# A change to a kernel

A Trainium2 kernel in Tile. Each change is traced through the code before it is run; then its result is given, and at the end why.

## The inputs

From the reference program:

~~~python
D_MODEL = 1024
BATCH = 1
SEQ = 2048
DEPTH = 1
DEC_BATCH = 8
DEC_SEQ = 16
PAST_LEN = 512
CHUNK = 64
M_HEADS = 4
M_HEAD_DIM = 128
M_WIDTH = M_HEADS * M_HEAD_DIM
A_Q_HEADS = 8
A_KV_HEADS = 2
A_HEAD_DIM = 64
A_GROUP = A_Q_HEADS // A_KV_HEADS
A_WIDTH = A_Q_HEADS * A_HEAD_DIM
KV_WIDTH = A_KV_HEADS * A_HEAD_DIM
MIX_WIDTH = M_WIDTH + A_WIDTH
IN_WIDTH = 4 * M_WIDTH + 2 * M_HEADS + A_WIDTH + 2 * KV_WIDTH
WINDOW = 128
WIN_CHUNKS = WINDOW // CHUNK
ROPE_THETA = 10000.0
D_FF = 2816
UP_WIDTH = 2 * D_FF
CONV_W = 3
LN_EPS = 1e-5
DEEPNORM_ALPHA = (2 * DEPTH) ** 0.25
DEEPNORM_BETA = (8 * DEPTH) ** -0.25
kernel_name = 'hybrid_mlstm_swa_convffn_stream_step'
_drawn_inputs = setup_inputs
def setup_inputs(seed: int = 0) -> dict:
    key = jax.random.key(seed)
    ks = jax.random.split(key, 24)
    def nrm(k, shape, scale):
        return jax.random.normal(k, shape, jnp.float32) * scale
    return {
        'x_prompt': nrm(ks[0], (BATCH, SEQ, D_MODEL), 1.0),
        'x_sample': nrm(ks[1], (DEC_BATCH, DEC_SEQ, D_MODEL), 1.0),
        'state_mlstm_C': nrm(ks[2], (DEPTH, DEC_BATCH, M_HEADS, M_HEAD_DIM, M_HEAD_DIM), 0.3),
        'state_mlstm_n': nrm(ks[3], (DEPTH, DEC_BATCH, M_HEADS, M_HEAD_DIM), 0.3),
        'state_mlstm_m': nrm(ks[4], (DEPTH, DEC_BATCH, M_HEADS), 1.0),
        'cache_swa_k': nrm(ks[5], (DEPTH, DEC_BATCH, WINDOW, A_KV_HEADS, A_HEAD_DIM), 1.0),
        'cache_swa_v': nrm(ks[6], (DEPTH, DEC_BATCH, WINDOW, A_KV_HEADS, A_HEAD_DIM), 1.0),
        'state_conv': nrm(ks[7], (DEPTH, DEC_BATCH, CONV_W - 1, UP_WIDTH), 1.0),
        'w_in': nrm(ks[8], (DEPTH, D_MODEL, IN_WIDTH), D_MODEL ** -0.5),
        'b_igate': nrm(ks[9], (DEPTH, M_HEADS), 0.1),
        'b_fgate': jnp.linspace(3.0, 6.0, M_HEADS, dtype=jnp.float32)[None, :] + nrm(ks[10], (DEPTH, M_HEADS), 0.1),
        'g_mlstm_norm': 1.0 + nrm(ks[11], (DEPTH, M_WIDTH), 0.02),
        'attn_sinks': nrm(ks[12], (DEPTH, A_Q_HEADS), 0.5),
        'w_out': nrm(ks[13], (DEPTH, MIX_WIDTH, D_MODEL), MIX_WIDTH ** -0.5 * DEEPNORM_BETA),
        'ln1_g': 1.0 + nrm(ks[14], (DEPTH, D_MODEL), 0.02),
        'ln1_b': nrm(ks[15], (DEPTH, D_MODEL), 0.02),
        'w_up': nrm(ks[16], (DEPTH, D_MODEL, UP_WIDTH), D_MODEL ** -0.5),
        'w_conv': nrm(ks[17], (DEPTH, CONV_W, UP_WIDTH), CONV_W ** -0.5),
        'b_conv': nrm(ks[18], (DEPTH, UP_WIDTH), 0.02),
        'w_down': nrm(ks[19], (DEPTH, D_FF, D_MODEL), D_FF ** -0.5 * DEEPNORM_BETA),
        'ln2_g': 1.0 + nrm(ks[20], (DEPTH, D_MODEL), 0.02),
        'ln2_b': nrm(ks[21], (DEPTH, D_MODEL), 0.02),
    }
def setup_inputs(seed=0):
    import zlib
    import numpy as np
    out = dict(_drawn_inputs(seed))
    spreads = {}
    factors = {'g_mlstm_norm': 21.665,
     'attn_sinks': 200.0,
     'ln1_g': 2.758,
     'ln1_b': 2.75,
     'b_conv': 6.948,
     'ln2_g': 25.864,
     'ln2_b': 24.016,
     'cache_swa_k': 6.852,
     'cache_swa_v': 5.457}
    for name, (base, spread) in spreads.items():
        noise = np.random.default_rng([zlib.crc32(name.encode()), seed]).standard_normal(out[name].shape)
        drawn = base * np.exp(spread * noise) if base else spread * noise
        out[name] = __import__('jax').numpy.asarray(drawn.astype(out[name].dtype))
    for name, factor in factors.items():
        out[name] = (out[name] * factor).astype(out[name].dtype)
    return out
~~~

## The kernel

This version passes the check below. Parts that the changes do not touch are left out, as marked.

~~~python
from contextlib import ExitStack, nullcontext
import numpy as np
import concourse.bass as bass
import concourse.tile as tile
from concourse import mybir
F32 = mybir.dt.float32
F32R = mybir.dt.float32r
AF = mybir.ActivationFunctionType
ALU = mybir.AluOpType
AX = mybir.AxisListType
P = 128
D = 1024
KD = D // P
SEQ = 2048
DB = 8
DS = 16
NPT = SEQ // P
NT = NPT + 1
TOK = NT * P
MH = 4
FF = 2816
NFF = FF // P
NUP = 2 * NFF
EPS = 1e-5
ALPHA = 2.0 ** 0.25
KSCALE = float(np.float32(128.0 ** -0.5))
NEG = -1e30
RING = 3
NBANKS = 5
HOLDS = {"pm": 6500, "pgr": 4000, "pnum": 5000, "ppo": 6500}
WB = 4
IBLOCKS = [[0, 1, 2, 3, 16], [4, 5, 6, 7], [8, 9, 10, 11], [12, 13, 14, 15]]
OBLOCKS = [[16, 0, 1], [2, 3, 4, 5], [6, 7, 8, 9], [10, 11, 12, 13], [14, 15]]
NG = 5
# ... lines 35 to 41 stand in the diff
DORDER = (1, 2, 4, 6, 5, 3, 7)
DLAST = (1, 2, 4, 6, 5, 7, 3)
DUNITS = [range(k, min(k + 2, NK2)) for k in range(0, NK2, 2)]
def _consts():
    c = {}
    c["ident"] = np.eye(P, dtype=np.float32)
    l = np.arange(P)
    c["mcau"] = np.where(l[:, None] <= l[None, :], 0.0, NEG).astype(np.float32)
    c["mblk"] = np.where((l[:, None] <= l[None, :]) & (l[:, None] // DS == l[None, :] // DS), 0.0, NEG).astype(np.float32)
    ch = l[:, None] // 64
    kc = l[None, :] // 64
    own = np.where(kc <= ch, 0.0, NEG)
    prev = np.where(kc >= ch, 0.0, NEG)
    c["mswa"] = np.concatenate([own, prev, own], 1).astype(np.float32)
    half = 32
    inv = (np.float32(10000.0) ** (-np.arange(half, dtype=np.float32) / np.float32(half))).astype(np.float32)
    pos = np.concatenate([np.arange(SEQ), 512 + np.tile(np.arange(DS), DB)]).astype(np.float32)
    ang = (pos[:, None] * inv[None, :]).astype(np.float32)
    rp = np.stack([np.cos(ang), -np.sin(ang), np.sin(ang)], 1).astype(np.float32)
    c["rope"] = rp.reshape(NT, P, 3, half).transpose(1, 0, 2, 3)
    sel = np.zeros((36, MH), np.float32)
    for h in range(MH):
        sel[h, h] = sel[32 + h, h] = -1.0
    c["sel"] = sel
    segs = np.ones((MH, P), np.float32)
    segs[:, ::DS] = 0.0
    rst = np.zeros((MH, P), np.float32)
    rst[:, ::DS] = -3e38
    c["seg"] = np.stack([np.zeros((MH, P), np.float32), segs, rst], 1)
    return c
def _layout(i):
    f = lambda n: np.asarray(i[n], dtype=np.float32)
    a = dict(_consts())
    x = np.concatenate([f("x_prompt")[0], f("x_sample").reshape(P, D)], 0)
    a["x"] = x.reshape(NT, P, D)
    a["xq"] = x[:SEQ].reshape(4, 2, HT, 2, 4, P).transpose(0, 3, 1, 5, 4, 2)
    a["xs"] = x[SEQ:].reshape(P, KD, P).transpose(2, 1, 0)
    w = f("w_in")[0]
    qa = w[:, 2056:2568].reshape(D, 2, 4, 64).transpose(0, 2, 1, 3).reshape(D, 512)
    qk = [np.concatenate([w[:, c:c + HT], w[:, 512 + c:512 + c + HT]], 1) for c in (0, HT)]
    wi = np.stack([*qk, qa, w[:, 1536:2048], w[:, 1024:1536]], 0)
    a["wi"] = wi.reshape(NG, 2, 4, P, 2, HT).transpose(0, 4, 1, 3, 2, 5)
    w4 = np.concatenate([w[:, 2052:2056], w[:, 2048:2052], w[:, 2568:2824]], 1)
    a["wg"] = w4.reshape(4, 2, P, 264).transpose(0, 2, 1, 3)
    wo = f("w_out")[0]
    wa = wo[512:].reshape(2, 4, 64, D).transpose(1, 0, 2, 3).reshape(512, D)
    wo = np.concatenate([wo[:512], wa], 0)
    a["wo"] = wo.reshape(4, 2, P, 2, 512).transpose(3, 0, 2, 1, 4)
    a["wup"] = f("w_up")[0].reshape(KD, P, NUP, P).transpose(2, 1, 0, 3)
    a["wdn"] = f("w_down")[0].reshape(NFF, P, D)
    a["cw"] = np.concatenate([f("w_conv")[0].reshape(3, NUP, P), f("b_conv")[0].reshape(1, NUP, P)], 0).transpose(2, 1, 0)
    a["sconv"] = f("state_conv")[0].reshape(DB, 2, NUP, P).transpose(3, 2, 0, 1)
    a["kcT"] = f("cache_swa_k")[0].reshape(DB, P, P).transpose(2, 0, 1)
    a["vc"] = f("cache_swa_v")[0].reshape(DB, P, P).transpose(1, 0, 2)
    c0 = f("state_mlstm_C")[0].transpose(2, 1, 0, 3)
    n0 = f("state_mlstm_n")[0].transpose(2, 1, 0)[..., None]
    a["cn0"] = np.concatenate([c0, n0], -1)
    a["m0"] = f("state_mlstm_m")[0].T
    gb = np.concatenate([f("b_fgate")[0], f("b_igate")[0]])
    a["gb"] = np.broadcast_to(gb, (P, 8))
    a["gm"] = f("g_mlstm_norm").reshape(MH, P).T
    sk = f("attn_sinks")[0].reshape(2, 4)
    a["sink"] = np.broadcast_to(sk.reshape(8), (P, 8))
    a["sinkx"] = np.repeat(sk.reshape(8), DS).reshape(P, 1)
    for n in ("ln1_g", "ln1_b", "ln2_g", "ln2_b"):
        a[n] = f(n)
    return {n: np.ascontiguousarray(v, dtype=np.float32) for n, v in a.items()}
OUTS = {
    "y": (NT, P, D),
    "cn_p": (P, MH, 129), "m_p": (MH, 1), "kv_p": (P, 256), "conv_p": (P, NUP, 2),
    "cn_s": (P, MH, DB, 129), "m_s": (MH, DB), "kv_s": (P, 256), "conv_s": (P, NUP, DB, 2),
}
def _results(r):
    C = np.ascontiguousarray
    y = r["y"].reshape(TOK, D)
    cp, cs = r["cn_p"], r["cn_s"]
    return (
        C(y[:SEQ].reshape(1, SEQ, D)), C(y[SEQ:].reshape(DB, DS, D)),
        C(cp[:, :, :128].transpose(1, 0, 2)[None, None]), C(cp[:, :, 128].T[None, None]),
        C(r["m_p"].reshape(1, 1, MH)),
        C(r["kv_p"][:, :128].reshape(1, 1, P, 2, 64)), C(r["kv_p"][:, 128:].reshape(1, 1, P, 2, 64)),
        C(r["conv_p"].transpose(2, 1, 0).reshape(1, 1, 2, 2 * FF)),
        C(cs[:, :, :, :128].transpose(2, 1, 0, 3)[None]), C(cs[:, :, :, 128].transpose(2, 1, 0)[None]),
        C(r["m_s"].T[None]),
        C(r["kv_s"][:, :128].reshape(1, DB, DS, 2, 64)), C(r["kv_s"][:, 128:].reshape(1, DB, DS, 2, 64)),
        C(r["conv_s"].transpose(2, 3, 1, 0).reshape(1, DB, 2, 2 * FF)),
# ... lines 128 to 162 left out
class Prog:
    def __init__(self, tc, a):
        self.tc, self.nc, self.a = tc, tc.nc, a
    def pool(self, name, bufs=1, space=None, **kw):
# ... lines 167 to 169 left out
    def split(self, hi, lo, src):
        nc = self.nc
        nc.scalar.copy(hi, src)
# ... lines 173 to 178 left out
    def run(self):
        PS = bass.MemoryType.PSUM
        nb = len(OBLOCKS)
        with ExitStack() as es:
# ... lines 183 to 206 left out
            for b in range(nb - 1):
# ... lines 208 to 215 left out
            dense = self.o_block(nb - 1)
# ... lines 217 to 234 left out
            self.f2, f2cm = enter("f2sb")
            self.f3, f3cm = enter("f3sb")
# ... lines 237 to 239 left out
            self.f2, f2cm = enter("dsb")
# ... lines 241 to 243 left out
    def setup(self):
# ... lines 245 to 258 left out
        self.zw = [dp.tile([4, P, 1024], F32, name=f"zw{j}") for j in range(NFF)]
        self.zc = [dp.tile([P, 2, len(FBLOCKS[0]) * P], F32, name=f"zc{j}") for j in range(NFF)]
        self.zM = [dp.tile([1, MH, P + 1], F32, name=f"zM{i}") for i in range(2)]
        self.zt = dp.tile([2, NK2, P, D], F32, name="zt")
        self.zf = [dp.tile([NFF, P, len(b) * P], F32, name=f"zf{i}") for i, b in enumerate(FBLOCKS)]
# ... lines 264 to 273 left out
    def i_begin(self):
        self.ib = [self.dps.tile([P, 512], F32, name="dps", tag="dps") for _ in range(3)]
        it = []
        nb = len(IBLOCKS)
        for b in range(nb):
# ... lines 279 to 283 left out
            for g in range(NG):
# ... lines 285 to 290 left out
                elif g + 1 < NG:
# ... lines 292 to 296 left out
            if b + 1 < nb:
# ... lines 298 to 300 left out
        for i in it:
            if i[0] == "p":
                uq.append(i)
            elif ("g", i[3], 0) not in uq:
# ... lines 305 to 308 left out
        self.us = self.ur = 0
# ... lines 310 to 319 left out
    def half(self, shape):
        n = self.halves[0]
        self.halves[0] += 1
        if self.extra is not None:
            e = (n - self.extra) % (2 * WB + 2)
            if e < 2:
                return self.wx.tile(shape, F32R, name="w", tag="wex", bufs=2)
        self.turn = 1 - self.turn
        return self.wp.tile(shape, F32R, name="w", tag=("wlo", "whi")[self.turn], bufs=WB)
# ... lines 329 to 343 left out
    def next_raw(self):
# ... lines 345 to 352 left out
        if u[0] == "p":
# ... lines 354 to 368 left out
            elif self.kept(u):
# ... lines 370 to 374 left out
        elif u[0] == "g":
# ... lines 376 to 381 left out
    def next_split(self):
        V = self.nc.vector
        if self.us >= self.ur:
            return False
        u = self.uq[self.us]
# ... lines 387 to 389 left out
        self.us += 1
        if u[0] == "g":
            e = self.raw_of.pop(u)
            w = self.half([P, 2, 2, 264])
# ... lines 394 to 397 left out
        hi, lo = self.half([P, 1024]), self.half([P, 1024])
# ... lines 399 to 401 left out
        elif u[0] == "p" and u[1] == 0:
# ... lines 403 to 410 left out
    def split_first(self, g, s, hi, lo):
        nc, V = self.nc, self.nc.vector
# ... lines 413 to 421 left out
        elif s == 6:
# ... lines 423 to 439 left out
        elif s in (3, 5, 4):
# ... lines 441 to 449 left out
    def x_steps(self, b, *steps):
        nc, V = self.nc, self.nc.vector
        r = lambda q: self.xr[b, q]
        for s in steps:
# ... lines 454 to 457 left out
            elif s == "t2":
                V.tensor_add(self.xt[0], self.xt[0], r(1))
            elif s == "t4":
                V.tensor_sub(r(4), r(3), self.xt[0])
                self.xt[1] = True
            elif s == "t1":
                V.tensor_sub(r(2), r(2), r(1))
            else:
# ... lines 466 to 468 left out
                for i in range(n):
                    k = slice(i * 4 // n, (i + 1) * 4 // n)
                    nc.scalar.copy(h[:, k], x[:, k])
                    V.tensor_sub(l[:, k], x[:, k], h[:, k].bitcast(F32))
    def x_single(self, *steps):
        nc, V = self.nc, self.nc.vector
        raw = self.single_raw
        for i in steps:
# ... lines 477 to 480 left out
            nc.scalar.copy(t[:, 0], src)
# ... lines 482 to 488 left out
    def i_dense(self):
        nc, a = self.nc, self.a
        nb = len(IBLOCKS)
# ... lines 492 to 520 left out
        after = None
        for item in self.items:
# ... lines 523 to 530 left out
            if item[0] == "t":
# ... lines 532 to 539 left out
                if ti == 1:
                    if b + 1 < nb:
# ... lines 542 to 545 left out
                elif ti == 3 and b or ti == 4:
# ... lines 547 to 565 left out
            if g == last and b + 1 < nb:
# ... lines 567 to 574 left out
            if g == last and b + 1 == nb and s in (7, 5, 2, 3):
# ... lines 576 to 578 left out
            if b >= nb // 2 and g < last:
# ... lines 580 to 584 left out
        self.logs_of(nb - 1)
# ... lines 586 to 624 left out
    def i_keys(self, b, ti, ps):
# ... lines 626 to 628 left out
        nc.scalar.copy(kv, ps[:, 8:264])
        nc.scalar.copy(self.gates[b][:, ti, :], ps[:, :8])
# ... lines 631 to 642 left out
    def i_out(self, b, g, i, j, src):
        nc = self.nc
        ev = src if i else self.zev()
        if g == 3:
            nc.scalar.activation(ev, src, AF.Tanh, scale=0.5)
            nc.vector.tensor_scalar_add(ev, ev, 1.0)
        elif not i:
            nc.scalar.copy(ev, src)
# ... lines 651 to 653 left out
    def i_after(self, b, g, s):
        nc, V = self.nc, self.nc.vector
        A, B, C = self.ib
        copy = lambda d, x: nc.scalar.activation(d, x, AF.Copy, scale=KSCALE) if g < 2 else nc.scalar.copy(d, x)
        def add(u):
            if g < 2:
                V.scalar_tensor_tensor(u, C, KSCALE, u, op0=ALU.mult, op1=ALU.add)
            else:
                V.tensor_add(u, C, u)
        if s == 1 and g == 0:
            return nc.scalar.copy(B, A).ins
        elif s == 6:
            self.u2 = self.zev()
            copy(self.u2, B)
        elif s == 2:
            self.i_out(b, g, 0, 0, A)
        elif s == 5:
            u4 = self.zev()
            copy(u4, B)
            add(u4)
            self.i_out(b, g, 1, 1, u4)
        elif s == 4:
            add(self.u2)
            self.i_out(b, g, 1, 0, self.u2)
            if b == 0:
                self.i_batch(g)
        elif s == 3:
            self.i_out(b, g, 0, 1, B)
            if g + 1 < NG:
                nc.scalar.copy(B, A)
    def i_batch(self, g):
# ... lines 685 to 688 left out
        if g == 2:
            nc.scalar.copy(ev, ps)
# ... lines 691 to 693 left out
        if g < 2:
            nc.scalar.copy(ev[:, :HT], ps[:, :HT])
            nc.scalar.activation(ev[:, HT:], ps[:, HT:], AF.Copy, scale=KSCALE)
            self.trans = g, ev
            return
        if g == 3:
            nc.scalar.activation(ev, ps, AF.Tanh, scale=0.5)
            nc.vector.tensor_scalar_add(ev, ev, 1.0)
        else:
            nc.scalar.copy(ev, ps)
        nc.sync.dma_start((self.zog, self.zv)[g - 3][t], ev)
    def i_transposes(self):
# ... lines 706 to 712 left out
        nc.scalar.copy(out, ps.rearrange("p a b -> p (a b)"))
# ... lines 714 to 718 left out
        nc, V = self.nc, self.nc.vector
# ... lines 720 to 734 left out
    def rope(self, A, t, nt):
        V = self.nc.vector
        n = A.shape[-1]
        B = self.mp.tile([P, 512], F32, name="rb", tag="rb", bufs=1)[:, :n]
        r, i0 = self.angles[t]
        cos, ms, sin = [r[:, i0:i0 + nt, i:i + 1, :] for i in range(3)]
        w = A.rearrange("p (t x d) -> p t x d", t=nt, d=32)
        h = lambda z, s: z.rearrange("p (t h s d) -> p t h s d", t=nt, s=2, d=32)[:, :, :, s]
        over = lambda z: z.to_broadcast([P, nt, n // (64 * nt), 32])
        V.tensor_mul(h(B, 0), h(A, 1), over(ms))
        V.tensor_mul(h(B, 1), h(A, 0), over(sin))
        V.tensor_mul(w, w, cos.to_broadcast([P, nt, n // (32 * nt), 32]))
        V.tensor_add(A, A, B)
# ... lines 748 to 754 left out
    def x_pair(self, b, p):
        nc, nb = self.nc, len(OBLOCKS)
# ... lines 757 to 765 left out
        nc.scalar.copy(h, raw)
# ... lines 767 to 794 left out
    def t_setup(self):
# ... lines 796 to 823 left out
        self.C = self.work("C", [P, MH, 129], bufs=2)
        nc.vector.memset(self.C, 0.0)
# ... lines 826 to 832 left out
    def gate_logs(self, b):
# ... lines 834 to 841 left out
        V = nc.vector
        V.scalar_tensor_tensor(e, x, -1.0, x, op0=ALU.mult, op1=ALU.min)
# ... lines 844 to 849 left out
        for c in (15.0, 13.0, 11.0, 9.0, 7.0, 5.0, 3.0):
            V.scalar_tensor_tensor(p, p, 1.0 / c, s2, op0=ALU.add, op1=ALU.mult)
        V.scalar_tensor_tensor(p, p, 1.0, s, op0=ALU.add, op1=ALU.mult)
        V.tensor_scalar_min(x, x, 0.0)
        V.scalar_tensor_tensor(x, p, -2.0, x, op0=ALU.mult, op1=ALU.add)
# ... lines 855 to 866 left out
    def y_row(self, i, b, M):
        self.nc.vector.scalar_tensor_tensor(self.ay[i][32:36], b, -1.0, M, op0=ALU.mult, op1=ALU.subtract)
# ... lines 869 to 886 left out
    def m_chain(self):
# ... lines 888 to 911 left out
        nc.sync.dma_start(self.a["cn_p"], self.C)
    def m_rows(self, t, b, ti):
        V = self.nc.vector
# ... lines 915 to 917 left out
        V.tensor_tensor_scan(bc, lf, self.seg[:, 0], 0.0, op0=ALU.add, op1=ALU.add)
        V.tensor_sub(a_, li, bc)
        V.tensor_tensor_scan(M, self.seg[:, 0], a_, self.mc, op0=ALU.add, op1=ALU.max)
# ... lines 921 to 951 left out
    def m_exps(self, dt, col):
        for h in range(MH):
            self.nc.scalar.activation(dt[:, h], dt[:, h], AF.Exp, bias=col[:, h:h + 1])
    def m_inter(self, wi):
        for h in range(MH):
            self.nc.scalar.activation(wi[:, h, :P], wi[:, h, :P], AF.Exp, bias=wi[:, h, P:], scale=-1.0)
# ... lines 958 to 971 left out
    def m_norm(self, num, emt, og):
        nc = self.nc
        V = nc.vector
# ... lines 975 to 984 left out
        for h in range(MH):
            V.scalar_tensor_tensor(hn[:, h], num[h // 2][:, h % 2, :P], mv[:, h, 0:1], og[:, h], op0=ALU.subtract, op1=ALU.mult)
# ... lines 987 to 993 left out
    def m_scaled(self, hn):
        hn, s, r = hn
        self.nc.vector.tensor_mul(s, s, r)
        for h in range(MH):
            self.nc.scalar.activation(hn[:, h], hn[:, h], AF.Copy, scale=s[:, h:h + 1])
# ... lines 999 to 1001 left out
    def m_out(self, t, hn):
# ... lines 1003 to 1007 left out
        for h in range(MH):
            nc.scalar.activation(mix[:, h], ps[:, h], AF.Copy, scale=self.gm[:, h:h + 1])
        self.mix_out(t, 0, mix)
    def m_tile(self, t, load):
        nc = self.nc
        V = nc.vector
# ... lines 1014 to 1033 left out
        for j in range(2):
            ps = self.bank([P, 2, 129], "pnum")
            for i in range(2):
                h = 2 * j + i
                nc.tensor.matmul(ps[:, i], sd[:, h], v1[:, h], start=True, stop=False)
                nc.tensor.matmul(ps[:, i], qk[:, h], self.C[:, h], start=False, stop=True)
            num.append(ps)
        Cn = self.work("C", [P, MH, 129], bufs=2)
        for j in range(2):
# ... lines 1043 to 1046 left out
            for i in range(2):
                h = 2 * j + i
                V.scalar_tensor_tensor(Cn[:, h], self.C[:, h], wi[:, h, P - 1:P], ps[:, i], op0=ALU.mult, op1=ALU.add)
        self.C = Cn
# ... lines 1051 to 1091 left out
    def swa(self, t):
        nc = self.nc
        V = nc.vector
# ... lines 1095 to 1110 left out
        def scores(j0):
# ... lines 1112 to 1120 left out
            for kvh in range(2):
                for j in range(2):
                    c = 2 * kvh + j
                    V.tensor_tensor_reduce(out=sc[:, c, :N], in0=ps[kvh][:, j, :nk].rearrange("p a b -> p (a b)"), in1=mask, scale=1.0, scalar=-3e38,
                                           op0=ALU.add, op1=ALU.max, accum_out=mx[:, c:c + 1])
            w = lambda x: x.rearrange("p (k j) -> p k j", k=2)
            V.scalar_tensor_tensor(w(mx), w(mx), -0.125, sink[1], op0=ALU.mult, op1=ALU.min)
            V.tensor_add(w(es), sink[0], w(mx))
            return sc, mx, es, sm
        def exps(sc, mx, es, sm):
            nc.scalar.activation(es, es, AF.Exp)
            for j in range(4):
                nc.scalar.activation(sc[:, j, :N], sc[:, j, :N], AF.Exp, bias=mx[:, j:j + 1], scale=0.125, accum_out=sm[:, j:j + 1])
        def divided(sc, mx, es, sm):
            V.tensor_add(sm, sm, es)
            V.reciprocal(sm, sm)
            for j in range(4):
                nc.scalar.activation(sc[:, j, :N], sc[:, j, :N], AF.Copy, scale=sm[:, j:j + 1])
# ... lines 1139 to 1152 left out
        for kt in range(nk + 1):
            new = self.work("pth", [P, 2, 512], bufs=2) if kt < nk else None
            for kvh in range(2) if kt < nk else ():
# ... lines 1156 to 1158 left out
                nc.scalar.copy(new[:, kvh], pp)
# ... lines 1160 to 1169 left out
        nc.scalar.copy(mix.rearrange("p a b -> p (a b)"), po)
        self.mix_out(t, 4, mix)
    def t_sample(self):
        nc, a = self.nc, self.a
        V = nc.vector
# ... lines 1175 to 1185 left out
        V.tensor_tensor_scan(bc, self.seg[:, 1], lf, 0.0, op0=ALU.mult, op1=ALU.add)
        V.tensor_sub(a_, li, bc)
        V.tensor_copy(ar, a_)
        V.tensor_max(ar[:, ::DS], ar[:, ::DS], self.m0)
        V.tensor_tensor_scan(M, self.seg[:, 2], ar, 0.0, op0=ALU.add, op1=ALU.max)
        ms = self.one("r_ms", [MH, DB])
        V.tensor_add(ms, bc[:, DS - 1::DS], M[:, DS - 1::DS])
        nc.sync.dma_start(a["m_s"], ms)
        b3 = lambda r: r.rearrange("p (b l) -> p b l", b=DB)
        V.tensor_sub(b3(x), b3(M), self.m0.rearrange("p (b o) -> p b o", o=1).to_broadcast([MH, DB, DS]))
# ... lines 1196 to 1215 left out
        def state(h):
            cn = self.work("qk" if h == 2 else "pth", [P, DB, 129], bufs=2, name="cns")
# ... lines 1218 to 1220 left out
        qm = [self.work("sc", [P, DB * P], bufs=2, name="qm") for i in range(2)]
# ... lines 1222 to 1225 left out
        last = lambda w, h, b0, n: w[:, h, DS - 1::DS].rearrange("p (b o) -> p b o", o=1)[:, b0:b0 + n].to_broadcast([P, n, 129])
        def weighted(h):
            vws = []
            for tag, b0 in zip((("qh", "ql", "qa"), ("mixa", "v1", "hn"))[h % 2], (0, 3, 6)):
                nb = min(3, DB - b0)
                vw = self.work(tag, [P, nb, 129], bufs=2 if tag == "v1" else 1, name="vws")
                V.tensor_mul(vw, v1[:, h:h + 1, :].to_broadcast([P, nb, 129]), last(dt, h, b0, nb))
                vws.append((vw, b0, nb))
            return vws
        vws = weighted(0)
        for j in range(2):
            ps = self.bank([P, 2, 129], "pnum")
            for i in range(2):
# ... lines 1239 to 1243 left out
                dg = bass.AP(q.tensor, q.offset, [list(q.ap[0]), [P + DS, DB], [1, DS]])
                V.tensor_copy(dg, b3(qw[:, h]))
                nc.tensor.matmul(ps[:, i], sd[:, h], v1[:, h], start=True, stop=False)
                for bb in range(DB):
                    nc.tensor.matmul(ps[:, i], q[:, bb * P:(bb + 1) * P], cn[:, bb], start=False, stop=bb == DB - 1)
                nc.gpsimd.tensor_mul(cn, cn, last(wi, h, 0, DB))
                for vw, b0, nb in vws:
                    pc = self.bank([P, 3, 129], "pcs")
                    nc.tensor.matmul(pc[:, :nb].rearrange("p b e -> p (b e)"), ktok[:, h], vw.rearrange("p b e -> p (b e)"), start=True, stop=True)
                    V.tensor_add(cn[:, b0:b0 + nb], cn[:, b0:b0 + nb], pc[:, :nb])
# ... lines 1254 to 1266 left out
    def swa_cache(self, half):
        nc, a = self.nc, self.a
        HB = DB // 2
        bs = slice(half * HB, half * HB + HB)
# ... lines 1271 to 1275 left out
    def swa_sample(self, load, kvc):
        nc, a = self.nc, self.a
        V = nc.vector
# ... lines 1279 to 1281 left out
        qs = self.work("qh", [P, DB, 64], name="qs")
        V.tensor_copy(qs.rearrange("p b (j l) -> p j b l", j=4), pq.rearrange("p j (b l) -> p j b l", b=DB))
# ... lines 1284 to 1287 left out
        NK = P + DS
        HB = DB // 2
        sk = self.sinkx.to_broadcast([P, HB])
        for half in range(2):
            bs = slice(half * HB, half * HB + HB)
            kc, vc = kvc
            vn = self.work("pth", [DS, HB, P], bufs=2, name="vn")
            nc.sync.dma_start(vn, self.zkv[t][half * 64:half * 64 + 64, P:].rearrange("(b l) e -> l b e", b=HB))
            sc = self.work("sc", [P, HB, NK], bufs=2, name="scs")
            mx, es, sm = [self.work(n, [P, HB], bufs=2) for n in ("amx", "aes", "asm")]
            for b0 in (0, 2):
                ps = self.bank([P, 2, NK], "pscs")
                for i in range(2):
                    b = half * HB + b0 + i
                    for kvh in range(2):
                        rs = slice(64 * kvh, 64 * kvh + 64)
                        nc.tensor.matmul(ps[rs, i, :P], qs[rs, b], kc[rs, b0 + i], start=True, stop=True)
                        nc.tensor.matmul(ps[rs, i, P:], qs[rs, b], ks[rs, b * DS:(b + 1) * DS], start=True, stop=True)
                V.tensor_reduce(mx[:, b0:b0 + 2], ps, axis=AX.X, op=ALU.max)
                V.tensor_copy(sc[:, b0:b0 + 2], ps)
            V.scalar_tensor_tensor(mx, mx, 0.125, sk, op0=ALU.mult, op1=ALU.max)
# ... lines 1309 to 1311 left out
            for b in range(HB):
                nc.scalar.activation(sc[:, b], sc[:, b], AF.Exp, bias=mx[:, b:b + 1], scale=0.125, accum_out=sm[:, b:b + 1])
# ... lines 1314 to 1319 left out
            pp2 = self.bank([DS, HB, P], "ppt2")
# ... lines 1321 to 1323 left out
            nc.scalar.copy(pts[:, 0], pp)
            nc.scalar.copy(pts[:DS, 1], pp2)
            yield 860, 2500
            for kvh in range(2):
                po = self.bank([64, HB, 64], "ppo")
                cs = slice(64 * kvh, 64 * kvh + 64)
                for b in range(HB):
                    nc.tensor.matmul(po[:, b], vc[:, b, cs], pts[:, 0, b, cs], start=True, stop=False)
                    nc.tensor.matmul(po[:, b], vn[:, b, cs], pts[:DS, 1, b, cs], start=False, stop=True)
                (V.tensor_copy if kvh else nc.scalar.copy)(
                    mix[cs].rearrange("p j (b l) -> p j b l", b=DB)[:, :, bs], po.rearrange("p b (j l) -> p j b l", j=4))
            if half == 0:
                kvc = self.swa_cache(1)
            yield 1900, 500 if half else 7000
        self.mix_out(t, 4, mix)
    def norm_last(self, y, g, bb, dst, st):
        nc, V = self.nc, self.nc.vector
        mv, s = self.stats(y, st)
        for c in (slice(0, 512), slice(512, 1024)):
            V.scalar_tensor_tensor(y[:, c], y[:, c], mv[:, 0:1], g[:, c], op0=ALU.subtract, op1=ALU.mult)
        for c in (slice(0, 512), slice(512, 1024)):
            V.scalar_tensor_tensor(y[:, c], y[:, c], s[:, 0:1], bb[:, c], op0=ALU.mult, op1=ALU.add)
            nc.sync.dma_start(dst[:, c], y[:, c])
    def stats(self, y, st=None):
        nc = self.nc
        V = nc.vector
        half = st is not None
        if not half:
# ... lines 1352 to 1354 left out
        for i in range(half, 2):
# ... lines 1356 to 1360 left out
    def norm(self, y, g, bb, z):
        V = self.nc.vector
# ... lines 1363 to 1365 left out
        mv, s = self.stats(y, st)
        yield
        V.scalar_tensor_tensor(y, y, mv[:, 0:1], g, op0=ALU.subtract, op1=ALU.mult)
        yield
        V.scalar_tensor_tensor(y, y, s[:, 0:1], bb, op0=ALU.mult, op1=ALU.add)
        self.nc.sync.dma_start(z, y)
    def o_setup(self):
        self.ln1, self.norms, self.ynext = [], [], []
        for n in ("ln1_g", "ln1_b"):
            t = self.mp.tile([P, D], F32, name="o_" + n, tag="o_" + n)
            self.nc.sync.dma_start(t, self.a[n].to_broadcast([P, D]))
            self.ln1.append(t)
    def o_x(self, t):
        y = self.xp.tile([P, D], F32, name="ymix", tag=("oh1", "ol1", "oh2", "ol2")[self.ny % 4], bufs=1)
        self.ny += 1
        self.nc.sync.dma_start(y, self.a["x"][t])
        return y
    def o_block(self, b):
        nc, nb = self.nc, len(OBLOCKS)
        tiles = OBLOCKS[b]
        ys = self.ynext + [self.o_x(t) for t in tiles[len(self.ynext):]]
        self.ynext = []
        outs = [self.fp.tile([P, D], F32, name="ymix", tag="hst", bufs=2) for _ in tiles] if b == nb - 1 else ys
        for hf in range(2):
            c = slice(hf * 512, hf * 512 + 512)
            steps = 0
            for cost, ti, ps in self.group(b, tiles, 8 * b + 4 * hf, hf == 1):
                yield cost
                if ps is None:
                    steps += 1
                    if hf and b + 1 < nb and steps == 8 * len(tiles) - 6:
                        self.ynext = [self.o_x(t) for t in OBLOCKS[b + 1][:2]]
                    if steps % 2 == 0 and self.norms and next(self.norms[0], self) is self:
                        del self.norms[0]
                    if hf == 0 and b and self.sums < NK2 and steps in (2, 14, 20):
                        self.d_sums(self.sums, (2, 14, 20).index(steps))
                        self.sums += steps == 20
                    continue
                y = outs[ti]
                nc.vector.scalar_tensor_tensor(y[:, c], ys[ti][:, c], ALPHA, ps, op0=ALU.mult, op1=ALU.add)
                if hf and b < nb - 1:
                    self.norms.append(self.norm(y, *self.ln1, self.zh[tiles[ti]]))
        assert b < nb - 1 or self.sums == NK2
        self.late = list(zip(outs, tiles))
    def late_done(self, dense):
        for i, cost in enumerate(dense):
            if i == 12:
                self.i_done = len(IBLOCKS)
            yield cost
    def o_late(self):
        nc, V = self.nc, self.nc.vector
        st = []
        for y, t in self.late:
            st.append(self.stats(y))
            yield
        for hf in range(2):
            c = slice(hf * 512, hf * 512 + 512)
            gb = self.f3.tile([P, 2, 512], F32, name="lnp", tag="th", bufs=1)
            for i, n in enumerate(("ln1_g", "ln1_b")):
                nc.sync.dma_start(gb[:, i], self.a[n][:, c].to_broadcast([P, 512]))
            yield
            yield
            for (y, t), (mv, s) in zip(self.late, st):
                V.scalar_tensor_tensor(y[:, c], y[:, c], mv[:, 0:1], gb[:, 0], op0=ALU.subtract, op1=ALU.mult)
                V.scalar_tensor_tensor(y[:, c], y[:, c], s[:, 0:1], gb[:, 1], op0=ALU.mult, op1=ALU.add)
                if hf:
                    nc.sync.dma_start(self.zh[t], y)
                yield
    def f_setup(self):
        nc, a, fp = self.nc, self.a, self.fp
        one = lambda n, sh, dt=F32: fp.tile(sh, dt, name=n, tag=n, bufs=1)
        self.cw = one("cw", [P, NUP, 4])
        nc.sync.dma_start(self.cw, a["cw"])
        nc.vector.tensor_scalar_mul(self.cw[:, :NFF], self.cw[:, :NFF], 0.5)
# ... lines 1440 to 1451 stand in the diff
        tiles = FBLOCKS[b]
        hs = {}
        tags = ["hst", "hst"] if b else ["hh1", "hl1", "hh7", "hl7", "hh6", "hl6"]
        def load(ti):
            if ti < len(tiles):
                tag = tags[ti] if ti < len(tags) else "hst"
                hs[ti] = fp.tile([P, D], F32, name="hst", tag=tag, bufs=2 if tag == "hst" else 1)
                (nc.sync if b else nc.scalar).dma_start(hs[ti], self.zh[tiles[ti]])
        for ti in range(len(tags)):
            load(ti)
        yield
        for ti in range(len(tiles)):
            for i in range(2):
                ps = self.fup.tile([P, 4, P], F32, name="fht", tag="fht", bufs=2)
                for k in range(4):
                    nc.tensor.transpose(ps[:, k], hs[ti][:, (4 * i + k) * P:(4 * i + k + 1) * P], self.ident)
                nc.scalar.copy(R[:, 4 * i:4 * i + 4, ti * P:(ti + 1) * P], ps)
                if i == 1:
                    load(ti + len(tags))
                yield
    def f_tokens(self, b, *steps):
        V = self.nc.vector
        R, W = self.hraw[b], len(FBLOCKS[b]) * P
        h = W // 2
        r1, r2, r3, r4 = R[:, :4, :h], R[:, :4, h:W], R[:, 4:, :h], R[:, 4:, h:W]
        src = {1: r1, 7: r2, 6: r2, 2: r3, 5: r1, 3: r4, 4: r3}
        for s in steps:
            if s == "t1":
                V.tensor_sub(r1, r2, r1)
            elif s == "t3":
                V.tensor_sub(r2, r4, r2)
            elif s == "t2":
                V.tensor_sub(r2, r4, r1)
            elif s == "t4":
                V.tensor_sub(r3, r3, r2)
            else:
                pool = self.fp if s in (1, 7, 6) else self.f3 if s == 4 else self.f2
                hi = pool.tile([P, 4, 384], F32R, name=f"hh{s}", tag=f"hh{s}", bufs=1)
                lo = pool.tile([P, 4, 384], F32R, name=f"hl{s}", tag=f"hl{s}", bufs=1)
                self.split(hi[:, :, :h], lo[:, :, :h], src[s])
                self.hc[b, s] = hi[:, :, :h], lo[:, :, :h]
    def f_slot(self, dt=F32R):
        self.slot = (self.slot + 1) % 10
        if self.slot < 8:
            return self.wp.tile([P, KD, P], dt, name="uw", tag=("whi", "wlo")[self.slot % 2], bufs=WB)
        return self.wx.tile([P, KD, P], dt, name="uw", tag="wex", bufs=2)
    def f_raw(self, b, j):
        nc = self.nc
        v, g = [self.wp.tile([P, KD, P], F32, name=n, tag="wraw", bufs=4) for n in ("wv", "wg")]
        nc.sync.dma_start(v, self.a["wup"][j])
        if b == 0:
            nc.sync.dma_start(g, self.a["wup"][NFF + j])
        else:
            nc.sync.dma_start(g[:, 4:], self.a["wup"][NFF + j][:, 4:])
        self.wr[b, j] = v, g
    def f_next(self):
        nc, V = self.nc, self.nc.vector
        if self.made >= len(self.seq):
            return False
        b, j, s = self.seq[self.made]
        self.made += 1
        if s == 1:
            if (b, j) not in self.wr:
                self.f_raw(b, j)
            if b == 0:
                v, g = self.wr[b, j]
                s12, s34 = self.f_slot(F32), self.f_slot(F32)
                V.tensor_add(s12[:, :4], g[:, :4], g[:, 4:])
                V.tensor_sub(s34[:, :4], v[:, :4], g[:, :4])
                V.tensor_sub(s12[:, 4:], s12[:, :4], v[:, :4])
                V.tensor_sub(s34[:, 4:], v[:, 4:], s12[:, 4:])
                self.wr[b, j] = v, g, s12, s34
        if s == 5 and (b, j) != (len(FBLOCKS) - 1, NFF - 1):
            self.f_raw(b + (j + 1) // NFF, (j + 1) % NFF)
        w = self.f_slot().rearrange("p (i k) m -> p i k m", i=2)
        i = SUMS.index(s) if s in SUMS else None
        keep = None if i is None else self.zw[j][i].rearrange("p (i k m) -> p i k m", i=2, k=4)
        if b and i is not None:
            nc.sync.dma_start(w.bitcast(F32), keep)
        else:
            r = self.wr[b, j]
            q = {1: lambda: r[0][:, :4], 2: lambda: r[0][:, 4:], 4: lambda: r[1][:, 4:], 5: lambda: r[2][:, :4],
                 6: lambda: r[2][:, 4:], 7: lambda: r[3][:, :4], 3: lambda: r[3][:, 4:]}[s]()
            self.split(w[:, 0], w[:, 1], q)
            if i is not None:
                nc.sync.dma_start(keep, w.bitcast(F32))
        self.wc[b, j, s] = w[:, 0], w[:, 1]
        return True
    def f_ups(self, n):
        nc = self.nc
        self.sconv, self.convs = [self.f3.tile([P, 2, NFF, DB, 2], F32, name=n_, tag=n_, bufs=1) for n_ in ("sconv", "convs")]
        for _ in range(AHEAD - n):
            self.f_next()
        nc.sync.dma_start(self.sconv, self.a["sconv"].rearrange("p (v j) b r -> p v j b r", v=2))
        self.banks = [[pool.tile([P, 512], F32, name=n, tag=n) for _ in range(3)] for pool, n in ((self.fup, "fup"), (self.dps, "dps"))]
        self.f_tokens(0, 2)
        late = self.o_late()
        nb = len(FBLOCKS)
        nxt = None
        for i, (b, j, s) in enumerate(self.seq):
            if s == 6 and j == 6 and b + 1 < nb:
                nxt = self.f_hT(b + 1)
            if i in (0, 4):
                self.f_written(i // 4, (b, j, s))
            self.f_product(b, j, s)
            while self.made < min(i + 1 + (AHEAD if b == 0 else AHEAD + 2), len(self.seq)):
                self.f_next()
            self.f_after(b, j, s)
            if i < 4:
                self.f_tokens(0, *((5,), (3,), ("t4",), (4,))[i])
            if j >= 2 and s in (6, 5):
                next(late, None)
            if nxt and s in (6, 5):
                next(nxt, None)
            if b + 1 < nb and j == NFF - 1:
                if s == 1:
                    for _ in nxt:
                        pass
                    nxt = None
                self.f_tokens(b + 1, *{1: (1, "t1", "t3"), 7: (7, "t2"), 6: (6,), 2: (2,), 5: (5, "t4"), 3: (3,), 4: (4,)}[s])
            if b == nb - 1 and j == NFF - 3 and s == 6:
                self.d_begin()
            if b == nb - 1 and j == NFF - 1 and s not in (1, 7):
                self.d_weights()
                if s != 4:
                    self.d_tokens()
        nc.sync.dma_start(self.a["conv_p"], self.prev.rearrange("p v j r -> p (v j) r"))
        nc.sync.dma_start(self.a["conv_s"], self.convs.rearrange("p v j b r -> p (v j) b r"))
    def f_written(self, i, product):
        self.nc.tensor.matmul(self.banks[i][1], self.wc[product][0][:, 0], self.hc[0, 1][0].rearrange("p k m -> p (k m)")[:, :512],
                              start=True, stop=True, skip_group_check=True)
    def f_product(self, b, j, s):
        h = len(FBLOCKS[b]) * P // 2
        ps = self.banks[j % 2][{1: 0, 2: 0, 6: 1, 5: 1, 3: 1, 7: 2, 4: 2}[s]][:, :h]
        wh, wl = self.wc.pop((b, j, s))
        hh, hl = self.hc[b, s]
        mm = self.nc.tensor.matmul
        for k in range(4):
            for i, (l, r) in enumerate(((wh, hh), (wh, hl), (wl, hh))):
                mm(ps, l[:, k], r[:, k], start=s in (1, 7) and k == 0 and i == 0, stop=k == 3 and i == 2, skip_group_check=True)
    def f_after(self, b, j, s):
        nc, f2 = self.nc, self.f2
        V, S = nc.vector, nc.scalar
        W = len(FBLOCKS[b]) * P
        h = W // 2
        has_s = NPT in FBLOCKS[b]
# ... lines 1598 to 1643 stand in the diff
        self.f_gate(c, b, j, WP, n)
        i = (b - 1) * NFF + j
        i = i if i < 18 else i - 6 if 24 <= i < 28 else None
        if b and i is not None:
            W0 = len(FBLOCKS[0]) * P
            c = self.f3.tile([P, 2, 768], F32, name="cc", tag="cc", bufs=2)[:, :, :W0]
            nc.sync.dma_start(c, self.zc[i])
            self.f_gate(c, 0, i, W0, W0)
    def f_gate(self, c, b, j, WP, n):
        nc, V = self.nc, self.nc.vector
        W = len(FBLOCKS[b]) * P
        th = self.f3.tile([P, 768], F32, name="th", tag="th", bufs=1)[:, :n]
        nc.scalar.activation(th, c[:, 1], AF.Tanh, scale=0.5)
        V.scalar_tensor_tensor(th, th, 1.0, c[:, 1], op0=ALU.add, op1=ALU.mult)
        V.tensor_mul(c[:, 0], th, c[:, 0])
        nc.sync.dma_start(self.zf[b][j, :, :WP], c[:, 0, :WP])
        if n > WP:
            nc.sync.dma_start(self.zf[b][j, :, WP:].rearrange("p (b l) -> p b l", b=DB),
                              c[:, 0, WP:].rearrange("p (b l) -> p b l", b=DB)[:, :, 2:])
    def d_begin(self):
        nb = len(FBLOCKS)
        self.dseq = [(b, s, u) for b in range(nb) for s in (DLAST if b == nb - 1 else DORDER) for u in range(len(DUNITS))]
        self.dw, self.df, self.dr, self.in_down = {}, {}, {}, False
        self.nw = self.nt = self.ring = 0
        self.dq = {}
        nu = len(DUNITS)
        for u in range(nu):
            self.d_load(0, 1, u)
            for b in range(nb):
                n = 7 * nu * b + u
                for q, at in ((1, n - 2 * nu + 4), (2, n - nu + 4), (3, n + 4), (4, n + 4)):
                    if b or q > 2:
                        self.dq.setdefault(at, []).append((b, q, u))
    def d_shape(self, b):
        n = len(FBLOCKS[b])
        return n // 2 * P, (n % 2) * P
    def d_load(self, b, q, u):
        h, one = self.d_shape(b)
        if u == 0:
            pool, tag = (self.fp, "hraw") if q == 1 else (self.f2, f"r{q}")
            self.dr[b, q] = pool.tile([P, NK2, 384], F32, name=f"r{q}", tag=tag, bufs=1)
        r = self.dr[b, q]
        k0 = 0 if q in (1, 3) else NK2
        c0 = 0 if q in (1, 2) else h
        ks = slice(DUNITS[u][0], DUNITS[u][-1] + 1)
        z = self.zf[b][k0:k0 + NK2][ks].rearrange("k p m -> p k m")
        self.nc.sync.dma_start(r[:, ks, :h], z[:, :, c0:c0 + h])
        if one and q in (1, 2):
            self.nc.sync.dma_start(r[:, ks, h:h + one], z[:, :, 2 * h:])
    def d_weights(self):
        if self.nw >= len(self.dseq):
            return
        b, s, u = self.dseq[self.nw]
        self.nw += 1
        ks = DUNITS[u]
        m, k0, c0 = {1: (None, 0, 0), 2: (None, NK2, 0), 3: (None, NK2, 512), 5: (0, 0, 0), 7: (0, 0, 512), 4: (1, 0, 0), 6: (1, 0, 512)}[s]
        src = self.a["wdn"] if m is None else self.zt[m]
        src = src[k0 + ks[0]:k0 + ks[-1] + 1, :, c0:c0 + 512].rearrange("k p n -> p k n")
        n = len(ks) * 512
        raw = self.wp.tile([P, 1024], F32, name="wraw", tag="wraw", bufs=4)
        hi, lo = [self.f_slot().rearrange("p a b -> p (a b)") for _ in range(2)]
        v = lambda t: t[:, :n].rearrange("p (a b) -> p a b", b=512)
        self.nc.sync.dma_start(v(raw), src)
        self.split(hi[:, :n], lo[:, :n], raw[:, :n])
        self.dw[b, s, u] = v(hi), v(lo)
    def d_tokens(self):
        if self.nt >= len(self.dseq):
            return
        V = self.nc.vector
        b, s, u = self.dseq[self.nt]
        self.nt += 1
        h, one = self.d_shape(b)
        ks = slice(DUNITS[u][0], DUNITS[u][-1] + 1)
        n = len(DUNITS[u])
# ... lines 1718 to 1735 left out
    def f_downs(self):
        nc, a, f2 = self.nc, self.a, self.f2
        V, S = nc.vector, nc.scalar
# ... lines 1739 to 1753 left out
        nb, nu = len(FBLOCKS), len(DUNITS)
# ... lines 1755 to 1767 left out
        def after(s, p):
            ps = banks[role[s][2 if p == np_ else p]]
            ta, tb = (tiles[2 * np_], None) if p == np_ else (tiles[p], tiles[np_ + p])
            if s == 1:
                S.copy(banks[role[6][2 if p == np_ else p]], ps)
            elif s == 2:
                add(ta, 0, ps, True)
                if ta == last_tile:
                    V.bn_stats(st[:, 0], ys[ta][:, :512])
            elif s in (4, 6):
                add(tb, 0, ps, s == 4)
            elif s == 5 and tb is not None:
                add(tb, 1, ps, True)
            elif s == 7:
                add(tb, 0, ps, False)
                add(tb, 1, ps, False)
                pending.append(finish(tb, b, s))
            elif s == 3:
                add(ta, 1, ps, True)
                pending.append(finish(ta, b, s))
        def add(t, half, ps, first):
            y = ys[t][:, half * 512:half * 512 + 512]
            if first:
                V.scalar_tensor_tensor(y, y, ALPHA, ps, op0=ALU.mult, op1=ALU.add)
            else:
                V.tensor_add(y, y, ps)
        def finish(t, b, step):
            if b == nb - 1 and step == 3:
# ... lines 1796 to 1800 left out
            V.scalar_tensor_tensor(y, y, mv[:, 0:1], g, op0=ALU.subtract, op1=ALU.mult)
            yield
            V.scalar_tensor_tensor(y, y, sc[:, 0:1], bb, op0=ALU.mult, op1=ALU.add)
            (nc.sync if b == nb - 1 else nc.gpsimd).dma_start(a["y"][t], y)
        pending = []
        for g, (b, s, u) in enumerate(self.dseq):
# ... lines 1807 to 1810 left out
            if 0 <= u - 2 < len(ts):
                t = ts[u - 2]
                ys[t] = f2.tile([P, D], F32, name="yacc", tag="yacc", bufs=6)
# ... lines 1814 to 1819 left out
            last = b == nb - 1 and s == DLAST[-1]
# ... lines 1821 to 1823 left out
            elif u == 0:
# ... lines 1825 to 1827 left out
            elif u == nu - 1:
# ... lines 1829 to 1856 left out
~~~

## The check

Each version is built for the chip and then run in the instruction-level simulator with its race detector on. The run must end, and the outputs must be finite and agree with the reference within bounds. A version can fail by a data race, a semaphore race, a deadlock, NaN or inf, wrong values, a read of memory that it has not written, or a refusal by the build. The simulator fills memory that was never written with NaN and refuses most reads of bytes that still belong to an earlier tile. Tile gives a tile its slot at its first write; tiles of one tag take their slots in the order in which the code first writes them, while other ready work may be reordered; a deadlock over slots is found when the kernel is built.

## Change 1, to the kernel above

~~~diff
--- before.py
+++ after.py
@@ -35,7 +35,7 @@
 KEPT = 2
 HT = 2 * P
 FBLOCKS = [[0, 1, 2, 3, 4, 5], [6, 7, 8, 9, 10, 11], [12, 13, 14, 15, 16]]
-ORDER = ((0, 6), (0, 2), (0, 5), (1, 1), (0, 3), (1, 7), (0, 4))
+ORDER = ((0, 6), (-1, 4), (0, 2), (0, 5), (1, 1), (1, 7), (0, 3))
 SUMS = (6, 5, 7, 3)
 AHEAD = 6
 NK2 = NFF // 2
@@ -1440,12 +1440,15 @@
         self.prev = one("prev", [P, 2, NFF, 2])
         nc.vector.memset(self.prev, 0.0)
         self.hraw, self.hc, self.wr, self.wc = {}, {}, {}, {}
-        self.slot, self.made = -1, 0
+        self.slot, self.made, self.u2 = -1, 0, {}
         nb = len(FBLOCKS)
         pairs = [(b, j) for b in range(nb) for j in range(NFF)]
         self.seq = [(0, 0, 1), (0, 0, 7)]
         for g in range(len(pairs)):
-            self.seq += [(*pairs[g + d], s) for d, s in ORDER if g + d < len(pairs)]
+            self.seq += [(*pairs[g + d], s) for d, s in ORDER if 0 <= g + d < len(pairs)]
+        e = (nb - 1, NFF - 1)
+        self.seq[-3:] = [(*e, s) for s in (5, 2, 3, 4)][-3:]
+        self.seq[-4:] = [(*e, s) for s in (5, 2, 3, 4)]
     def f_hT(self, b):
         nc, fp = self.nc, self.fp
         self.hraw[b] = R = fp.tile([P, KD, 768], F32, name="hraw", tag="hraw", bufs=1)
@@ -1598,46 +1601,49 @@
         WP = W - P if has_s else W
         n = WP + (DB * (DS + 2) if has_s else 0)
         A, B, C = [x[:, :h] for x in self.banks[j % 2]]
+        dec = lambda z: z[:, m:].rearrange("p (b l) -> p b l", b=DB)
+        sam = lambda u: u[:, 2 + WP:2 + n].rearrange("p (b l) -> p b l", b=DB)
+        m = WP - h
+        half = lambda v: f2.tile([P, 770], F32, name=f"u{v}", tag=f"u{v}", bufs=1)
         if s == 1:
             S.copy(B, A)
-            return
-        if s == 7:
-            return
-        if s == 6:
-            u = f2.tile([P, 2, 770], F32, name="u", tag="u", bufs=1)
-            self.u = u, *[f2.tile([P, 384], F32, name=m, tag=m, bufs=1)[:, :h] for m in ("u2", "u4")]
-        u, u2, u4 = self.u
-        us = u[:, :, 2 + WP:2 + n].rearrange("p v (b l) -> p v b l", b=DB) if has_s else None
-        m = WP - h
-        dec = lambda z: z[:, m:].rearrange("p (b l) -> p b l", b=DB)
-        if s == 6:
+        elif s == 6:
+            self.u2[j % 2] = u2 = f2.tile([P, 384], F32, name="ua", tag="ua", bufs=2)[:, :h]
             S.copy(u2, B)
         elif s == 2:
-            S.copy(u[:, 0, 2:2 + h], A)
+            self.uv = half(0)
+            S.copy(self.uv[:, 2:2 + h], A)
         elif s == 5:
+            self.ug = u = half(1)
+            u4 = f2.tile([P, 384], F32, name="ub", tag="ub", bufs=1)[:, :h]
             S.copy(u4, B)
-            V.tensor_add(u[:, 1, 2 + h:2 + WP], C[:, :m], u4[:, :m])
+            V.tensor_add(u[:, 2 + h:2 + WP], C[:, :m], u4[:, :m])
             if has_s:
-                V.tensor_add(us[:, 1, :, 2:], dec(C), dec(u4))
+                V.tensor_add(sam(u)[:, :, 2:], dec(C), dec(u4))
         elif s == 3:
-            S.copy(u[:, 0, 2 + h:2 + WP], B[:, :m])
+            S.copy(self.uv[:, 2 + h:2 + WP], B[:, :m])
             if has_s:
-                S.copy(us[:, 0, :, 2:], dec(B))
-        if s != 4:
+                S.copy(sam(self.uv)[:, :, 2:], dec(B))
+        elif s == 4:
+            V.tensor_add(self.ug[:, 2:2 + h], C, self.u2[j % 2])
+        if s not in (3, 4):
             return
-        V.tensor_add(u[:, 1, 2:2 + h], C, u2)
-        nc.gpsimd.tensor_copy(u[:, :, 0:2], self.prev[:, :, j])
+        v, u = (0, self.uv) if s == 3 else (1, self.ug)
+        if v == 0:
+            self.cc = self.f3.tile([P, 2, 768], F32, name="cc", tag="cc", bufs=2)
+        c = self.cc[:, :, :n]
+        nc.gpsimd.tensor_copy(u[:, 0:2], self.prev[:, v, j])
         if has_s:
-            nc.gpsimd.tensor_copy(us[:, :, :, 0:2], self.sconv[:, :, j])
-        c = self.f3.tile([P, 2, 768], F32, name="cc", tag="cc", bufs=2)[:, :, :n]
-        for v in range(2):
-            w = [self.cw[:, v * NFF + j, i:i + 1] for i in range(4)]
-            S.activation(c[:, v], u[:, v, 2:2 + n], AF.Identity, bias=w[3], scale=w[2])
-            for i in (1, 0):
-                V.scalar_tensor_tensor(c[:, v], u[:, v, i:i + n], w[i], c[:, v], op0=ALU.mult, op1=ALU.add)
-        nc.gpsimd.tensor_copy(self.prev[:, :, j], u[:, :, WP:WP + 2])
+            nc.gpsimd.tensor_copy(sam(u)[:, :, 0:2], self.sconv[:, v, j])
+        w = [self.cw[:, v * NFF + j, i:i + 1] for i in range(4)]
+        S.activation(c[:, v], u[:, 2:2 + n], AF.Identity, bias=w[3], scale=w[2])
+        for i in (1, 0):
+            V.scalar_tensor_tensor(c[:, v], u[:, i:i + n], w[i], c[:, v], op0=ALU.mult, op1=ALU.add)
+        nc.gpsimd.tensor_copy(self.prev[:, v, j], u[:, WP:WP + 2])
         if has_s:
-            nc.gpsimd.tensor_copy(self.convs[:, :, j], us[:, :, :, DS:])
+            nc.gpsimd.tensor_copy(self.convs[:, v, j], sam(u)[:, :, DS:])
+        if v == 0:
+            return
         if b == 0:
             nc.sync.dma_start(self.zc[j], c)
             return
~~~

### Trace

1. Inventory.
   - `ORDER` moves product 4 of pair g-1 behind product 6 of pair g, and moves 7 ahead of 3.
   - `f_setup` makes `self.u2` a dict, bounds `g + d` below, and rewrites the tail of `self.seq` by two slice assignments.
   - `f_after` splits `u` [P,2,770] into `u0` and `u1` (one buffer each) and replaces `u2`/`u4` by `ua` (two buffers) and `ub` (one). The value half is convolved at s==3 and the gate half at s==4, with `self.cc` carried between them. PSUM banks A, B, C of set `j % 2` are touched as before.

2. First trips of `self.seq`. Pair indices are g = 0..65.
   - g=0 gives 6, 2, 5 of pair 0, then (1,1), (1,7), (0,3); (-1,4) is dropped by `0 <= g + d`.
   - With the two leading entries the list is i=0 (0,1), 1 (0,7), 2 (0,6), 3 (0,2), 4 (0,5), 5 (1,1), 6 (1,7), 7 (0,3), then (1,6), (0,4), (1,2), (1,5).
   - `f_written` at i=0 and i=4 still comes before (0,1) and (1,1). The has_written bits of both B banks are therefore set before the ScalarE copy seeds them. The Trainium skill's PSUM page says engine writes leave those bits alone, so products 6, 5 and 3 add to the seed.

3. Does product 4 of pair g-1 meet a restarted C bank? C of set (g-1)%2 is restarted by (g+1,7), which stands after (g-1,4) inside trip g. At (g,5), `V.tensor_add(u[:, 2 + h:2 + WP], C[:, :m], u4[:, :m])` needs C to hold product 7 alone, and (g,4) comes only in trip g+1. B of that set is reseeded by (g+1,1), after (g-1,3) in trip g-1. NFF=22 is even, so parity alternates across block ends too. The values hold.

4. Tiles carried over trips.
   - `ua` of pair j is written at 6 and read at (j,4), after (j+1,6) has taken the second buffer; (j+2,6) is later.
   - `u1` of j is last read in (j,4), before `half(1)` at (j+1,5).
   - `u0` of j is last read in (j,3), before (j+1,2).
   - `self.cc` is set at (j,3) and read at (j,4), before (j+1,3).
   - The extra `c` for `zc` lives inside one call, so two `cc` buffers serve.
   - The adds take one PSUM and one SBUF input on VectorE. The gpsimd copies touch SBUF only.

5. Token operands. At j==21, each `f_tokens(b + 1, s)` follows product (b,21,s), the last user of `hh{s}`. Step 2 reads r3 before "t4" changes it at s==5, and steps 3 and 4 come after. (b+1,0,4) is issued one trip later than (b,21,4), so the new operand exists. For block 0 the calls at i=1 and i=3 make 3 and 4 before i=7 and i=9.

6. Could the weight slots deadlock? In block 0 a pair takes s12=n, s34=n+1, w1=n+2, 7=n+3, previous 3=n+4, 6=n+5, previous 4=n+6, 2=n+7, 5=n+8, then the next pair's n+9, n+10, w1'=n+11, 7'=n+12, and own 3=n+13.
   - The split for 3 still reads s34. With n mod 10 = 8, s34 and s34' hold both `wex` buffers when w1' wants one.
   - The split for 3 writes slot index 1, tag `wlo`, whose old tiles are already consumed by their products. It needs neither w1' nor 7', so as other ready work it can run, release s34 and let w1' in.
   - s12 is last read by the split for 5 at n+8, before n+10.
   - `wraw`: the split (j,4) precedes (j+1,5), which loads pair j+2. No cycle found.

7. The tail, run by hand. Trip g=64 gives (64,6), (63,4), (64,2), (64,5), (65,1), (65,7), (64,3). Trip g=65 gives (65,6), (64,4), (65,2), (65,5), (65,3), five entries.
   - `self.seq[-3:] = ...[-3:]` replaces (65,2), (65,5), (65,3) with 2, 3, 4 of e. The tail is now (65,6), (64,4), (65,2), (65,3), (65,4).
   - `self.seq[-4:] = [(*e, s) for s in (5, 2, 3, 4)]` replaces the last four, which are (64,4), (65,2), (65,3), (65,4). The result is (65,6), (65,5), (65,2), (65,3), (65,4).
   - Entry (64,4), pair b=2, j=20, is overwritten. Does another entry supply it? `(-1, 4)` yields pair 64 only at g=65, so none does.

8. What the loss leaves undone. `f_after(2, 20, 4)` never runs, so:
   - `V.tensor_add(self.ug[:, 2:2 + h], ...)` and the gate convolution are skipped for j=20.
   - `nc.gpsimd.tensor_copy(self.convs[:, v, j], sam(u)[:, :, DS:])` with v=1, j=20 is skipped. Tile 16 is only in block 2, so `has_s` is true only there and no other block writes `convs[:, 1, 20]`.
   - `self.prev[:, 1, 20]` keeps block 1's rows, so `conv_p` has finite wrong values there.
   - `self.f_gate(c, b, j, WP, n)` is skipped. `zf[2][20]` is written nowhere else, because the `zc` path writes only `zf[0]`.

9. Who reads these bytes?
   - `nc.sync.dma_start(a["conv_s"], self.convs.rearrange(...))` at the end of `f_ups` reads the whole `convs` tile, including the 16 floats per partition of v=1, j=20.
   - `convs` is a tile of `self.f3`, a pool entered midway through `run`, so its SBUF bytes are either unwritten or left from an earlier pool's tile. The printed lines show no memset of it.
   - `d_load(2, 2, u)` reads `zf[2][11:22]`, including k=20, from DRAM that was never written. On a chip those values would then reach the `y` tiles of block 2.

10. Other tail effects. Order 5, 2, 3, 4 for e is sound on its banks: C holds 7 at 5, B gains 3 after 5, and `cc` is set at 3. By (65,6) every entry has been made, since the lookahead of 8 exceeds the four remaining. `d_weights` is still called five times. Growth in `f2` is about one extra 1536-byte buffer per partition; the pool total is left out.

11. Weighing. The dropped product is certain on every schedule, and nothing earlier is found to fail. The first effect in program order is the `conv_s` DMA reading `convs[:, 1, 20]`, never written under that tile; the `zf[2][20]` read follows. The forecast is a read of memory not written by the tile that owns it.

Verdict before the run: it reads memory that it has not written, or goes out of bounds (chance of passing: 3 in 100).

### Result

The version read memory that it had not written, or went out of bounds.

~~~text
RuntimeError: Attempt to read data for sbuf tensor convs_12025 (id: 1578) accessed memory that's potentially conflicting with
  - oh_10302 (line 765, 
~~~

## Trying a fix

Trace steps 7 to 9 found it: the `self.seq[-4:]` line overwrites (64,4), so `convs[:, 1, 20]` is never written. The message's `convs_12025` is that tile; its bytes still conflict with `oh_10302`, made at line 765. The message is cut after that. A repair must keep (64,4) and append (65,4).

~~~diff
--- before.py
+++ after.py
@@ -1448,6 +1448,5 @@
             self.seq += [(*pairs[g + d], s) for d, s in ORDER if 0 <= g + d < len(pairs)]
         e = (nb - 1, NFF - 1)
-        self.seq[-3:] = [(*e, s) for s in (5, 2, 3, 4)][-3:]
-        self.seq[-4:] = [(*e, s) for s in (5, 2, 3, 4)]
+        self.seq[-3:] = [(*e, s) for s in (5, 2, 3, 4)]
     def f_hT(self, b):
         nc, fp = self.nc, self.fp
~~~

Only (65,2), (65,5), (65,3) are replaced, so the tail reads (65,6), (64,4), (65,5), (65,2), (65,3), (65,4) and each pair has seven products. The missing `convs` and `zf[2][20]` writes return. No tile is added. The list grows by one; at the tail, pending products and the `d_weights` halves fill at most ten weight slots. The remaining risk is a fault in left-out lines of `d_tokens` or `f_downs`, judged small. Chance of passing: 88 in 100.

The patched version passed the check.

The run confirms that putting four entries in place of three clears the refusal, with the rest of the change kept. It cures the fault and gives up nothing. It does not test the ten-slot count, and the patched version was not run on a chip. "No tile is added" is false: against the failing version, (64,4) brings back one weight tile and one `th` tile, both in existing buffers.

## Why change 1 failed

The deciding rule is the check's: most reads of a tile's bytes are refused while they still belong to an earlier tile, and by the message this one is. Before the change no slice was assigned, and the two leading entries and `ORDER` together gave every pair its seven products.

By the code a chip would be harmed too: stale bytes would go out in `conv_s`, `zf[2][20]` would be loaded unwritten, and `prev[:, 1, 20]` would stay stale (not run).

The trace in hindsight. Step 7 decided it by running both slice assignments, and steps 8 and 9 followed the loss to the outputs; these hold. One phrase of step 11 is loose: the `conv_p` DMA stands one line before the `conv_s` DMA and already carries the wrong rows that step 8 names, so the `conv_s` DMA is the first read of unwritten bytes, not the first effect. Recounted: five entries in trip 65, 16 floats per partition for `convs[:, 1, 20]`, slot n+13 at index 1 for n mod 10 = 8, five `d_weights` calls.

Step 9 left open whether the bytes were fresh or another tile's; the message settles that with `oh`. The message gives no index, but by the printed `self.seq` and `f_after` every other slice of `convs` is written, and the pass after the return of (64,4) bears this out. In the patched version (64,4) runs, so `zf[2][20]` is written as well. The patched version keeps the bank order of step 3, the carried tiles of step 4 and the block-0 slot order of step 6; their doubts close for the build and the simulator only. In the tail, (65,5) precedes (65,2), as it did in the failing version.

To carry over. When a change patches the tail of a generated work list by negative slices, write out the last entries before and after each assignment, compare the lengths of both sides, and check that every (block, pair, step) still occurs once, since a dropped entry can leave its output slice unwritten or stale.
